# A change to a kernel

A Trainium2 kernel in Tile for eight cores. Each change is traced through the code before it is run; then its result is given, and at the end why.

## The inputs

From the reference program:

~~~python
D_MODEL = 1024
BATCH = 1
SEQ = 512
DEPTH = 2
GRID_W = 64
CTX_LEN = 256
HEAD_DIM = 64
A_HEADS = D_MODEL // 128
A_KV_HEADS = A_HEADS // 4
A_GROUP = A_HEADS // A_KV_HEADS
B_HEADS = D_MODEL // 256
B_VDIM = 2 * HEAD_DIM
A_WIDTH = A_HEADS * HEAD_DIM
B_WIDTH = B_HEADS * B_VDIM
D_MIX = A_WIDTH + B_WIDTH
A_Q = A_HEADS * HEAD_DIM
A_KV = A_KV_HEADS * HEAD_DIM
B_QK = B_HEADS * 2 * HEAD_DIM
B_V = B_HEADS * B_VDIM
COL_SIZES = (A_Q, A_KV, A_KV, B_QK, B_QK, B_V)
D_IN = sum(COL_SIZES)
D_FF = ((8 * D_MODEL // 3 + 127) // 128) * 128
CONV_W = 3
Q_BLOCK = 128
ROPE_THETA = 10000.0
EPS = 1e-6
kernel_name = "hybrid_gqa_diffattn_convffn_dit"
_drawn_inputs = setup_float32
def setup_float32(seed: int = 0) -> dict:
    key = jax.random.key(0)
    ks = jax.random.split(key, 24)
    f32 = jnp.float32
    nrm = lambda k, shape, s: jax.random.normal(k, shape, f32) * s
    return {
        "x": nrm(ks[0], (BATCH, SEQ, D_MODEL), 1.0),
        "c": nrm(ks[1], (BATCH, D_MODEL), 1.0),
        "ctx": nrm(ks[2], (BATCH, CTX_LEN, D_MODEL), 1.0),
        "c_ctx": nrm(ks[3], (D_MODEL,), 1.0),
        "w_ada": nrm(ks[4], (DEPTH, D_MODEL, 6 * D_MODEL), 0.3 * D_MODEL ** -0.5),
        "b_ada": nrm(ks[5], (DEPTH, 6 * D_MODEL), 0.02),
        "g_attn": 1.0 + nrm(ks[6], (DEPTH, D_MODEL), 0.02),
        "w_in": nrm(ks[7], (DEPTH, D_MODEL, D_IN), D_MODEL ** -0.5),
        "g_qa": 1.0 + nrm(ks[8], (DEPTH, HEAD_DIM), 0.02),
        "g_ka": 1.0 + nrm(ks[9], (DEPTH, HEAD_DIM), 0.02),
        "lam_q1": nrm(ks[10], (DEPTH, HEAD_DIM), 0.1),
        "lam_k1": nrm(ks[11], (DEPTH, HEAD_DIM), 0.1),
        "lam_q2": nrm(ks[12], (DEPTH, HEAD_DIM), 0.1),
        "lam_k2": nrm(ks[13], (DEPTH, HEAD_DIM), 0.1),
        "g_sub": 1.0 + nrm(ks[14], (DEPTH, B_VDIM), 0.02),
        "w_o": nrm(ks[15], (DEPTH, D_MIX, D_MODEL), D_MIX ** -0.5),
        "g_ffn": 1.0 + nrm(ks[16], (DEPTH, D_MODEL), 0.02),
        "w_up": nrm(ks[17], (DEPTH, D_MODEL, 2 * D_FF), D_MODEL ** -0.5),
        "conv_w": nrm(ks[18], (DEPTH, CONV_W, 2 * D_FF), CONV_W ** -0.5),
        "conv_b": nrm(ks[19], (DEPTH, 2 * D_FF), 0.02),
        "w_down": nrm(ks[20], (DEPTH, D_FF, D_MODEL), D_FF ** -0.5),
        "g_final": 1.0 + nrm(ks[21], (D_MODEL,), 0.02),
    }
def setup_float32(seed=0):
    import zlib
    import numpy as np
    out = dict(_drawn_inputs(seed))
    spreads = {}
    factors = {'g_attn': 8.0,
     'g_qa': 8.0,
     'g_ka': 8.0,
     'lam_q1': 8.0,
     'lam_k1': 8.0,
     'lam_q2': 4.483,
     'lam_k2': 3.747,
     'g_sub': 8.0,
     'g_ffn': 8.0,
     'conv_b': 8.0,
     'g_final': 2.742}
    for name, (base, spread) in spreads.items():
        noise = np.random.default_rng([zlib.crc32(name.encode()), seed]).standard_normal(out[name].shape)
        drawn = base * np.exp(spread * noise) if base else spread * noise
        out[name] = __import__('jax').numpy.asarray(drawn.astype(out[name].dtype))
    for name, factor in factors.items():
        out[name] = (out[name] * factor).astype(out[name].dtype)
    return out
def setup_inputs():
    return {k: jnp.asarray(v).astype(jnp.bfloat16) for k, v in setup_float32(0).items()}
~~~

## The kernel

This version passes the check below. Parts that the changes do not touch are left out, as marked.

~~~python
import math
import numpy as np
import ml_dtypes
from concourse import mybir
import concourse.bass as bass
BF = mybir.dt.bfloat16
F32 = mybir.dt.float32
HF = mybir.dt.float16
YS = 1.0 / 16
AF = mybir.ActivationFunctionType
ALU = mybir.AluOpType
AX = mybir.AxisListType
G = [list(range(8))]
EPS = 1e-6
D = 1024
NL, NCX = 512, 256
FF = 2816
FS = 352
CT = [(0, 128), (128, 128), (256, 96)]
def input_shard_spec():
    return {}
def _tables():
    ident = np.eye(128, dtype=np.float32)
# ... lines 24 to 33 left out
    rt = np.zeros((128, 128), np.float32)
# ... lines 35 to 43 left out
    col = np.tile(np.arange(64, dtype=np.float32), rows)
# ... lines 45 to 48 left out
    cs = np.stack([np.concatenate([cos, cos], 0), np.concatenate([sin, sin], 0)], 1)
    cs = np.stack([cs, cs * 0.125], 1)
    b = ml_dtypes.bfloat16
    return cb.astype(b), cs.astype(np.float16)
def kernel(tc, ins, outs):
    nc = tc.nc
    out = outs[0]
    V, S, P = nc.vector, nc.scalar, nc.gpsimd
    strict, prev = [False], [None]
    class PE:
        def _do(self, f, a, k):
            i = f(*a, **k)
            if strict[0] and prev[0] is not None:
                tc.add_manual_dep(i.ins, prev[0].ins.name, mybir.DependencyInfo(
                    mybir.DependencyClass.NoSync, mybir.DependencyReason.DATA), reason="order")
            prev[0] = i
            return i
        def matmul(self, *a, **k):
            return self._do(nc.tensor.matmul, a, k)
        def transpose(self, *a, **k):
            return self._do(nc.tensor.transpose, a, k)
    T = PE()
    cbn, csn = _tables()
    cb_d = nc.inline_tensor(cbn, name="cbtab")
    cs_d = nc.inline_tensor(csn, name="cstab")
    pid = nc.sync.partition_id()
    hd = pid // 2
    half = pid & 1
    kvh = pid // 4
    pid_pe = nc.tensor.partition_id()
# ... lines 79 to 83 left out
    with es:
        pool = es.enter_context(tc.sbuf_pool(name="sbuf", bufs=1))
        wk = es.enter_context(tc.sbuf_pool(name="wk", bufs=2))
        pp = es.enter_context(tc.psum_pool(name="ps", bufs=1))
        def sb(name, shape, dt=BF):
            return pool.tile(shape, dt, name=name)
        def tmp(tag, shape, dt=BF, bufs=2):
            n = int(np.prod(shape[1:]))
            tg, full, nb = tag, shape, bufs
            if tag not in ("y", "ss", "pT", "aT", "dg", "dgb", "sm", "nm", "b0", "b8", "bv", "lk", "rl", "nr", "nrc", "nw"):
                if dt == F32:
                    tg, nb, w = "f", 6, 512
                elif n > 512:
                    tg, nb, w = "k", 4, 768
                else:
                    tg, nb, w = "h", 6, 512
                t = wk.tile([128, w], dt, name=tag, tag=tg, bufs=nb)
                v = t[0:shape[0], 0:n]
                if len(shape) == 3:
                    v = v.rearrange("p (a b) -> p a b", a=shape[1])
                return v
            if tag in ("lk", "bv"):
                nb = 1
            return wk.tile(shape, dt, name=tag, tag=tag, bufs=nb)
        bank = pp.tile([128, 8, 512], F32, name="bank")
        nxt = [0, None]
        pinned = set()
        def psum(shape, dt, nb):
            b = nxt[0]
            while b + nb > 8 or any(x in pinned for x in range(b, b + nb)):
                b = 0 if b + nb >= 8 else b + 1
            nxt[0] = (b + nb) % 8
            nxt[1] = set(range(b, b + nb))
            v = bank[0:shape[0], b:b + nb, :].rearrange("p b f -> p (b f)")
            if dt != F32:
                v = v.bitcast(dt)
# ... lines 120 to 122 left out
            return v
        def ps(shape=(128, 512), dt=F32):
            return psum(shape, dt, 1)
        def psb(shape, dt=F32):
            return psum(shape, dt, 2)
        e0 = sb("e0", [128, 8, 4], F32)
# ... lines 129 to 149 left out
        trig = [None]
        def pool_op(i):
            if trig[0] is not None:
                after(i, trig[0], sync=False)
            return i
        def ld(o, i, eng=None):
            return (eng or nc.sync).dma_start(out=o, in_=i)
        def after(x, y, sync=True):
            tc.add_manual_dep(x.ins, y.ins.name, mybir.DependencyInfo(
                mybir.DependencyClass.Sync if sync else mybir.DependencyClass.NoSync, mybir.DependencyReason.DATA), reason="order")
# ... lines 160 to 174 left out
        late = []
        def ldx(t):
            return ld(xt[:, t, :], ins["x"][0, t * 128:(t + 1) * 128, :] if t < 4 else ins["ctx"][0, (t - 4) * 128:(t - 3) * 128, :])
# ... lines 178 to 181 left out
        for t in range(3, 6):
            late.append(ldx(t))
        late.append(ld(rowq[0:2, :].rearrange("p (j d) -> p j d", j=2), ins["g_qa"][:, :].unsqueeze(1).broadcast_to([2, 2, 64])))
        late.append(ld(rowq[2:4, :].rearrange("p (j d) -> p j d", j=2), ins["g_ka"][:, :].unsqueeze(1).broadcast_to([2, 2, 64])))
        win = [dict() for _ in range(2)]
        wtile = {n: sb("w" + n, [128, 8, 192 if n == "v" else 128]) for n in ("ak", "bk", "aq", "bq", "v")}
        def load_win(l):
            d = []
            for nm, off, w in (("bk", 1280 + hd * 128, 128), ("bq", 768 + hd * 128, 128),
                               ("ak", 512 + kvh * 64, 64), ("aq", hd * 128, 128), ("av", 640 + kvh * 64, 64), ("bv", 1792 + hd * 128, 128)):
                if nm == "ak":
                    t = wtile[nm]
                    dst = t[:, :, 0:64]
                elif nm in ("av", "bv"):
                    t = win[l]["v"] = wtile["v"]
                    dst = t[:, :, 0:64] if nm == "av" else t[:, :, 64:192]
                else:
                    t = wtile[nm]
                    dst = t[:]
                win[l][nm] = t
                d.append(ld(dst, ins["w_in"][l, :, bass.ds(off, w)].rearrange("(k p) f -> p k f", p=128)))
                if nm == "ak" and l == 0:
                    pool_op(P.tensor_copy(t[:, :, 64:128], t[:, :, 0:64]))
                elif nm == "ak":
                    d.append(ld(t[:, :, 64:128], ins["w_in"][l, :, bass.ds(off, w)].rearrange("(k p) f -> p k f", p=128)))
            return d
        w0 = load_win(0)
        late += w0[:2]
        cs = sb("cs", [128, 2, 512], HF)
        late.append(ld(cs[:], cs_d[:, 0, :, :]))
        csq = sb("csq", [128, 2, 256], HF)
        late.append(ld(csq[:], cs_d[:, 1, :, bass.ds(half * 256, 256)]))
        late += w0[2:]
        late.append(ld(rowf[0:16, :], ins["g_ffn"][:, :].rearrange("l (k p) -> (l k) p", p=128)))
        late.append(ld(rowf[16:18, :], ins["g_sub"][:, :]))
        wa1t = sb("wa1", [128, 4096])
        wa1 = wa1t[:].rearrange("p (k f) -> p k f", k=8)
        wa2 = wa2t[:].rearrange("p (k f) -> p k f", k=8)
        lamv = sb("lamv", [128, 4, 2, 64])
        for i, n in enumerate(["lam_q1", "lam_k1", "lam_q2", "lam_k2"]):
            late.append(ld(lamv[:, i], ins[n][:, :].flatten().partition_broadcast(128)))
        late.append(ld(wa1, ins["w_ada"][0, :, bass.ds(pid * 512 + 2048, 512)].rearrange("(k p) f -> p k f", p=128)))
        xo = sb("xo", [128, 6, 128])
        late.append(ld(xo[:, 0:4, :], ins["x"][0, :, bass.ds(pid * 128, 128)].rearrange("(t p) f -> p t f", p=128)))
        late.append(ld(xo[:, 4:6, :], ins["ctx"][0, :, bass.ds(pid * 128, 128)].rearrange("(t p) f -> p t f", p=128)))
        crow = sb("crow", [16, 352])
        for l in range(2):
            for gv in range(2):
                b0i = (l * 2 + gv) * 4
                late.append(ld(crow[b0i:b0i + 3, :], ins["conv_w"][l, :, bass.ds(pid * FS + gv * FF, FS)]))
                late.append(ld(crow[b0i + 3:b0i + 4, :], ins["conv_b"][l:l + 1, bass.ds(pid * FS + gv * FF, FS)]))
        wo, wu, wd = [], [], []
        for l in range(2):
# ... lines 235 to 241 left out
        def load_o(l):
            return [ld(wo[l][:], ins["w_o"][l, :, bass.ds(pid * 128, 128)].rearrange("(k p) f -> p k f", p=128))]
        def load_u(l):
            return [ld(wu[l][:, k2 * 4:k2 * 4 + 4, gv, :],
                       ins["w_up"][l, k2 * 512:(k2 + 1) * 512, bass.ds(pid * FS + gv * FF, FS)].rearrange("(k p) f -> p k f", p=128))
                    for gv in range(2) for k2 in range(2)]
        def load_d(l):
            return [ld(wd[l][0:w, i, :], ins["w_down"][l, bass.ds(pid * FS + o, w), :]) for i, (o, w) in enumerate(CT)]
        late += load_o(0) + load_u(0) + load_d(0)
        gfin = sb("gfin", [64, 512])
        ident, blk, rt = cb[:, 0:128], cb[:, 128:256], cb[:, 256:384]
# ... lines 253 to 255 left out
        identh = sb("identh", [128, 128], HF)
# ... lines 257 to 270 left out
        after(act_last, first_tbl, sync=False)
        silv = sil[:].rearrange("p (t k) -> p t k", t=2)
        def nl_tables(behind):
            i = nc.scalar.preload_act_table_set("natural_log_exp_and_others")
            after(i, behind, sync=False)
        nl_tables(act_last)
        def silu_tables(behind):
            i = nc.scalar.preload_act_table_set("silu_and_others")
            after(i, behind, sync=False)
        def warm(n):
            p_ = ps()
            for _ in range(n):
                T.matmul(p_[:], ident, cb[:, 0:512], start=True, stop=True)
        def bcast(dst, src, **kw):
            s = sems.pop(0)
            dst, src = (x if isinstance(x, bass.AP) else x[:] for x in (dst, src))
            n = cc.remote_dma_broadcast_einops(dst, src, remote_sem=s, **kw)
            cc.wait_inc(s, n, acquire=[dst])
            trig[0] = cc.last_trigger
        def ag(dst, src):
            n = len((src if isinstance(src, bass.AP) else src[:]).shape)
            ax = " ".join("abcd"[:n - 1])
            return bcast(dst, src, repeat=f"R p {ax} -> S p R {ax}")
        def ada(w, nj, dst, nm):
            p = ps([128, nj * 2])
            for j in range(nj):
                for k in range(8):
                    T.matmul(p[:, j * 2:j * 2 + 2], w[:, k, j * 128:(j + 1) * 128], silv[:, :, k], start=(k == 0), stop=(k == 7))
            s = sb(nm, [128, nj * 2], F32)
            ev = V.tensor_copy(s[:], p[:])
            ag(dst, s)
            return ev
# ... lines 303 to 313 left out
        mod = sb("mod", [128, 96, 2], F32)
        def mod_in(buf, lo, n):
            V.tensor_tensor(mod[:, lo:lo + n, :], buf[:].rearrange("p r (j t) -> p (r j) t", t=2),
                            bT[:, lo:lo + n].unsqueeze(2).broadcast_to([128, n, 2]), ALU.add)
# ... lines 318 to 320 left out
        shb = [[None, None], [None, None]]
        def mk_sh(l, v, nm):
            t = sb(nm, [128, 8, 2], HF)
            V.tensor_copy(t[:], mod[:, l * 48 + v * 8:l * 48 + v * 8 + 8, :])
            return t
# ... lines 326 to 343 left out
        for nh in range(2):
            ld(gfin[nh * 32:nh * 32 + 32, :], ins["g_final"][nh * 512:nh * 512 + 512].partition_broadcast(32))
        pts = [psb([128, 2, 1024], HF) for _ in range(3)]
        def x_tr(p_, c, t):
            T.transpose(p_[:, c % 2, t * 128:(t + 1) * 128], xnt[t // 2][:, t % 2, c * 128:(c + 1) * 128], identh[:])
        def x_ev(p_, c):
            if c % 8 in (1, 4, 7):
                S.activation(hl0[:, c, :], p_[:, c % 2, 0:512], AF.Identity, scale=gsc0[:, c, 0:1])
                S.activation(hc0[:, c, :], p_[:, c % 2, 512:768], AF.Identity, scale=gsc0[:, c, 1:2])
            else:
                V.tensor_scalar(hl0[:, c, :], p_[:, c % 2, 0:512], gsc0[:, c, 0:1], None, ALU.mult)
                V.tensor_scalar(hc0[:, c, :], p_[:, c % 2, 512:768], gsc0[:, c, 1:2], None, ALU.mult)
# ... lines 356 to 358 left out
        for c in range(6):
            x_ev(pts[c // 2], c)
        pts.append(psb([128, 2, 1024], HF))
        for t in range(6):
            for c in (6, 7):
                x_tr(pts[3], c, t)
        for c in (6, 7):
            x_ev(pts[3], c)
        pr = ps([128, 4], BF)
        T.transpose(pr[:], rowq[:], ident[0:4, 0:4])
        colq = sb("colq", [128, 4], F32)
        V.tensor_copy(colq[:], pr[:])
        gq8 = sb("gq8", [128, 2], F32)
        V.tensor_scalar(gq8[:], colq[:, 0:2], 0.125, None, ALU.mult)
        rtq, rtk, cosq, cosk = [], [], [], []
        def rope_tabs(l):
            gq, gk = colq[:, l:l + 1], colq[:, 2 + l:3 + l]
            a, b_, c_, d_ = sb(f"rtq{l}", [128, 128]), sb(f"rtk{l}", [128, 128]), sb(f"cq{l}", [128, 256], HF), sb(f"ck{l}", [128, 512], HF)
            pool_op(P.tensor_scalar(b_[:], rt, gk, None, ALU.mult))
            pool_op(P.tensor_scalar(d_[:], cs[:, 0], gk, None, ALU.mult))
            pool_op(P.tensor_scalar(a[:], rt, gq, None, ALU.mult))
            pool_op(P.tensor_scalar(c_[:], csq[:, 0], gq, None, ALU.mult))
            rtq.append(a), rtk.append(b_), cosq.append(c_), cosk.append(d_)
        rope_tabs(0)
        kTt = {a: sb("kT" + a, [128, 768], HF) for a in "ab"}
        qTt = {a: sb("qT" + a, [128, 384], HF) for a in "ab"}
        alt = sb("al", [128, 2, 256], HF)
        act = sb("act", [128, 3, 768])
        sdl = xbig[:, 0:4, :].rearrange("p a (b f) -> p (a b) f", b=2)
        sdc = xbig[:, 4:6, :].rearrange("p a (b f) -> p (a b) f", b=4)
        vAB = sb("vAB", [128, 6, 192], HF)
        def qkv_pre(l):
            W = win[l]
            sh = shb[l][0]
            names = ["ak", "bk", "aq", "bq"]
            pb0 = ps([128, 8])
            for i in (1, 3, 0, 2):
                n = names[i]
                for k in range(8):
                    T.matmul(pb0[:, i * 2:i * 2 + 2], W[n][:, k, :], sh[:, k, :], start=(k == 0), stop=(k == 7))
            b0 = tmp("b0", [128, 4, 2], F32)
            V.tensor_copy(b0[:].rearrange("p a t -> p (a t)"), pb0[:])
            b8 = tmp("b8", [128, 2], F32)
            V.tensor_scalar(b8[:], b0[:, 3, :], 0.125, None, ALU.mult)
            return b0, b8
        def qkv(l, hl, hc, hook=None, pre=None):
            last = l == 1
            W = win[l]
            sh = shb[l][0]
            b0, b8 = pre if pre else qkv_pre(l)
            pks, kbs, pins = {}, {}, {}
            pmr = []
            def norms(sq, n, nm):
                pm = psb([128, 768])
                for lo in range(0, n, 512):
                    hi = min(n, lo + 512)
                    T.matmul(pm[:, lo:hi], blk, sq[:, lo:hi], start=True, stop=True)
                lk = tmp(nm, [128, n], F32)
                S.activation(lk[:, 0:n], pm[:, 0:n], AF.Ln, bias=eps_ap)
                S.activation(lk[:, 0:n], lk[:, 0:n], AF.Exp, scale=-0.5)
                return lk
            def rope(a):
                i = 0 if a == "a" else 1
                pk, kb = pks[a], kbs[a]
                prots = [ps([128, 512]), ps([128, 256])]
                pinned.difference_update(pins[a])
                for (lo, n, bi, R, co, si, dst) in (
                        (0, 512, i, rtk[l][:] if a == "a" else rt, cosk[l][:] if a == "a" else cs[:, 0], cs[:, 1], kTt[a]),
                        (512, 256, i + 2, rtq[l][:] if a == "a" else rt, cosq[l][:] if a == "a" else csq[:, 0], csq[:, 1], qTt[a])):
                    prot = prots.pop(0)
                    T.matmul(prot[:], R, kb[:, lo:lo + n], start=True, stop=True)
                    t1 = tmp("t1", [128, 512], F32)
                    t2 = tmp("t2", [128, 512], F32)
                    V.scalar_tensor_tensor(t1[:, 0:n], pk[:, lo:lo + n], b0[:, bi, 0:1], co, ALU.add, ALU.mult)
                    V.tensor_tensor(t2[:, 0:n], prot[:], si, ALU.mult)
                    if a == "a":
                        V.tensor_tensor(t1[:, 0:n], t1[:, 0:n], t2[:, 0:n], ALU.add)
                        V.tensor_tensor(dst[:, 0:n], t1[:, 0:n], pmr[0][:, lo:lo + n], ALU.mult)
                    else:
                        V.tensor_tensor(dst[:, 0:n], t1[:, 0:n], t2[:, 0:n], ALU.add)
            for a in "ba":
                i = 0 if a == "a" else 1
                if a == "a" and last:
                    hook("mid")
                pk = pks[a] = psb([128, 768])
                pins[a] = nxt[1]
                pinned.update(nxt[1])
                for k in range(8):
                    T.matmul(pk[:, 0:512], W[a + "k"][:, k, :], hl[:, k, :], start=(k == 0), stop=(k == 7))
                if a == "a":
                    rope("b")
                    if last:
                        hook("mid2")
                for k in range(8):
                    T.matmul(pk[:, 512:768], W[a + "q"][:, k, :], hl[:, k, bass.ds(half_pe * 256, 256)], start=(k == 0), stop=(k == 7))
                kb = kbs[a] = tmp("kb", [128, 768], HF)
                S.activation(kb[:, 0:512], pk[:, 0:512], AF.Identity, bias=b0[:, i, 0:1])
                S.activation(kb[:, 512:768], pk[:, 512:768], AF.Identity, bias=b0[:, i + 2, 0:1])
                if a == "a":
                    sq = tmp("sqk", [128, 768])
                    S.activation(sq[:, 0:512], pk[:, 0:512], AF.Square, bias=b0[:, 0, 0:1])
                    S.activation(sq[:, 512:768], pk[:, 512:768], AF.Square, bias=b0[:, 2, 0:1])
            m = 256 if last else 384
            def ctx_part(a):
                i = 0 if a == "a" else 1
                pc = ps([128, 384])
                for k in range(8):
                    T.matmul(pc[:, 0:256], W[a + "k"][:, k, :], hc[:, k, :], start=(k == 0), stop=(k == 7))
                if not last:
                    for k in range(8):
                        T.matmul(pc[:, 256:384], W[a + "q"][:, k, :], hc[:, k, bass.ds(half_pe * 128, 128)], start=(k == 0), stop=(k == 7))
                if a == "b":
                    S.activation(kTt[a][:, 512:768], pc[:, 0:256], AF.Identity, bias=b0[:, 1, 1:2])
                    if not last:
                        S.activation(qTt[a][:, 256:384], pc[:, 256:384], AF.Identity, bias=b8[:, 1:2], scale=0.125)
                else:
                    cb_ = tmp("kcb", [128, 384], HF)
                    sc_ = tmp("sqc", [128, 384])
                    S.activation(sc_[:, 0:256], pc[:, 0:256], AF.Square, bias=b0[:, 0, 1:2])
                    V.tensor_scalar(cb_[:, 0:256], pc[:, 0:256], b0[:, 0, 1:2], colq[:, 2 + l:3 + l], ALU.add, ALU.mult)
                    if not last:
                        S.activation(sc_[:, 256:384], pc[:, 256:384], AF.Square, bias=b0[:, 2, 1:2])
                        V.tensor_scalar(cb_[:, 256:384], pc[:, 256:384], b0[:, 2, 1:2], gq8[:, l:l + 1], ALU.add, ALU.mult)
                    lc = norms(sc_, m, "lq")
                    V.tensor_tensor(kTt[a][:, 512:768], cb_[:, 0:256], lc[:, 0:256], ALU.mult)
                    if not last:
                        V.tensor_tensor(qTt[a][:, 256:384], cb_[:, 256:384], lc[:, 256:384], ALU.mult)
            def vbias():
                bv = tmp("bv", [128, 2, 192], F32)
                pbv = ps([128, 2, 192])
                for t in range(2):
                    for k in range(8):
                        T.matmul(pbv[:, t, :], sh[:, k, t:t + 1].broadcast_to([128, 128]), W["v"][:, k, :], start=(k == 0), stop=(k == 7))
                V.tensor_copy(bv[:], pbv[:])
                return bv
            def values(ts):
                for t in ts:
                    pv = ps([128, 2, 192])
                    for j in range(2):
                        tt = t + j
                        for k in range(8):
                            lhs = hl[:, k, tt * 128:(tt + 1) * 128] if tt < 4 else hc[:, k, (tt - 4) * 128:(tt - 3) * 128]
                            T.matmul(pv[:, j, :], lhs, W["v"][:, k, :], start=(k == 0), stop=(k == 7))
                    V.tensor_tensor(vAB[:, t:t + 2, :], pv[:], bvt[0][:, 0 if t < 4 else 1, :].unsqueeze(1).broadcast_to([128, 2, 192]), ALU.add)
            bvt = []
            pmr.append(norms(sq, 768, "lk"))
            if last:
                bvt.append(vbias())
                values([0])
                hook("ctx")
                rope("a")
                values([2])
                strict[0] = False
                ctx_part("b")
            else:
                ctx_part("b")
                rope("a")
            ctx_part("a")
            hb = attend_S(l, "b", 0, 2, 0, None, [0])
            if hook:
                hook(0)
            hb = attend_S(l, "b", 0, 2, 0, hb, [1])
            if not last:
                bvt.append(vbias())
                values([0])
            aTb = attend_T(l, "b", hb, [0], 0)
            ha = attend_S(l, "a", 0, 2, 0, None, [0])
            if not last:
                values([2])
            attend_T(l, "b", hb, [1], 0, aTb)
            ha = attend_S(l, "a", 0, 2, 0, ha, [1])
            values([4])
            aTa = attend_T(l, "a", ha, [0], 0)
            if hook:
                hook(1)
            attend_P(l, "b", aTb, 2, 0, alt)
            attend_T(l, "a", ha, [1], 0, aTa)
            attend_P(l, "a", aTa, 2, 0, alt)
            ag(ra_l[l], alt)
        force = []
        last_exp = [None]
        def attend_S(l, a, q0, nqt, k0, st=None, qts=None):
            kn = 768 - k0
            if st is None:
                st = {}, {}, tmp("sm", [128, 4], F32, 4), tmp("nm", [128, 4], F32, 4)
            pt, dg, sm, nm = st
            for qt in (range(nqt) if qts is None else qts):
                pss = [psb([128, kn]) for _ in range(2)]
                for lo in range(0, kn, 512):
                    hi = min(kn, lo + 512)
                    for j in range(2):
                        r = slice(j * 64, j * 64 + 64)
                        mm = T.matmul(pss[j][:, lo:hi], qTt[a][r, q0 + qt * 128:q0 + (qt + 1) * 128], kTt[a][r, k0 + lo:k0 + hi], start=True, stop=True)
                        if force:
                            after(mm, force.pop(), sync=False)
                for j in range(2):
                    x = qt * 2 + j
                    V.reduce_max(nm[:, x:x + 1], pss[j][:], axis=AX.X, negate=True)
                    pt[j, qt] = tmp("pT", [128, 768], HF, 8)
                    last_exp[0] = S.activation(pt[j, qt][:, 0:kn], pss[j][:], AF.Exp, bias=nm[:, x:x + 1], accum_out=sm[:, x:x + 1])
                V.reciprocal(sm[:, qt * 2:qt * 2 + 2], sm[:, qt * 2:qt * 2 + 2])
                for j in range(2):
                    x = qt * 2 + j
                    if a == "b" and j == 1:
                        dg[j, qt] = tmp("dgb", [128, 128], BF, 2)
                        (P if nqt == 2 else V).tensor_scalar(dg[j, qt][:], ident, sm[:, x:x + 1], nlam[:, l:l + 1], ALU.mult, ALU.mult)
                    else:
                        dg[j, qt] = tmp("dg", [128, 128], HF, 6)
                        (V if a == "a" or nqt == 1 else P).tensor_scalar(dg[j, qt][:], ident, sm[:, x:x + 1], None, ALU.mult)
            return st
        def attend_O(l, a, ptdg, q0, nqt, k0, dst):
            attend_P(l, a, attend_T(l, a, ptdg, range(nqt), k0), nqt, k0, dst)
        def attend_T(l, a, ptdg, qts, k0, aT=None):
            pt, dg = ptdg[0:2]
            nk = 6 - k0 // 128
            if aT is None:
                aT = {j: tmp("aT", [128, 6, 256], HF if a == "a" else BF, 3) for j in range(2 if a == "a" else 1)}
            for qt in qts:
                for j in aT:
                    p_ = psb([128, nk, 128])
                    for i in range(nk):
                        c = i * 128
                        if a == "a":
                            T.matmul(p_[:, i, :], pt[j, qt][:, c:c + 128], dg[j, qt][:], start=True, stop=True)
                        else:
                            T.matmul(p_[:, i, :], pt[0, qt][:, c:c + 128], dg[0, qt][:], start=True, stop=False)
                            T.matmul(p_[:, i, :], pt[1, qt][:, c:c + 128], dg[1, qt][:], start=False, stop=True)
                    o_ = aT[j][:, 0:nk, qt * 128:(qt + 1) * 128]
                    if j == 1:
                        V.tensor_copy(o_, p_[:])
                    else:
                        S.activation(o_, p_[:], AF.Copy)
            return aT
        def attend_P(l, a, aT, nqt, k0, dst):
            qn = nqt * 128
            kts = list(range(k0 // 128, 6))
            nk = len(kts)
            if a == "a":
                po = ps([128, qn])
                for j in range(2):
                    for i, kt in enumerate(kts):
                        T.matmul(po[j * 64:(j + 1) * 64, :], vAB[:, kt, 0:64], aT[j][:, i, 0:qn], start=(i == 0), stop=(i == nk - 1))
                S.activation(dst[:, 0, :], po[:], AF.Copy)
            else:
                po = ps([128, qn])
                for i, kt in enumerate(kts):
                    T.matmul(po[:], vAB[:, kt, 64:192], aT[0][:, i, 0:qn], start=(i == 0), stop=(i == nk - 1))
                sq = tmp("sqd", [128, 256])
                S.activation(sq[:, 0:qn], po[:], AF.Square)
                pm = ps([128, qn])
                T.matmul(pm[:], o128[:], sq[:, 0:qn], start=True, stop=True)
                rs = tmp("rsd", [128, 256], F32)
                S.activation(rs[:, 0:qn], pm[:], AF.Ln, bias=eps_ap)
                last_exp[0] = S.activation(rs[:, 0:qn], rs[:, 0:qn], AF.Exp, scale=-0.5)
                V.scalar_tensor_tensor(dst[:, 1, :], po[:], gsub[:, l:l + 1], rs[:, 0:qn], ALU.mult, ALU.mult)
        def wo_proj(l, buf, o, n, t):
            p_ = ps([128, n])
            for c in range(8):
                h, ab = c % 4, c // 4
                mw = T.matmul(p_[:], wo[l][:, c, :], buf[:, 2 * h:2 * h + 2, ab, :], start=(c == 0), stop=(c == 7))
            V.scalar_tensor_tensor(xres[:, o:o + n], p_[:], own[l][:, 2, t:t + 1], xres[:, o:o + n], ALU.mult, ALU.add)
            return mw
        def send_y(o, n, scale, hdst, sdst, nm):
            sq = tmp("sqy", [128, 512])
            S.activation(sq[:, 0:n], xres[:, o:o + n], AF.Square)
            y = tmp("y", [128, n], HF)
            V.tensor_scalar(y[:], xres[:, o:o + n], scale, None, ALU.mult)
            return lambda: send_b(n, sq, y, hdst, sdst)
        def send_b(n, sq, y, hdst, sdst):
            m = n // 128
            p_ = ps([128, m])
            for t in range(m):
                T.matmul(p_[:, t:t + 1], sq[:, t * 128:(t + 1) * 128], ones[:, 0:1], start=True, stop=True)
            s_ = tmp("ss", [128, m], F32)
            V.tensor_copy(s_[:], p_[:])
            ag(sdst, s_)
            ag(hdst, y)
        I32 = mybir.dt.int32
        def rsqrt_ms(o, ss, p, m):
            x, y, a = (tmp("nw", [128, 4], F32, 6) for _ in range(3))
            x, y, a = x[0:p, 0:m], y[0:p, 0:m], a[0:p, 0:m]
            V.tensor_scalar(x, ss, 1.0 / D, EPS, ALU.mult, ALU.add)
            V.tensor_scalar(y.bitcast(I32), x.bitcast(I32), 1, None, ALU.logical_shift_right)
            V.tensor_scalar(y.bitcast(I32), y.bitcast(I32), -1, 0x5F3759DF, ALU.mult, ALU.add)
            for it in range(3):
                V.tensor_tensor(a, y, y, ALU.mult)
                V.scalar_tensor_tensor(a, a, -0.5, x, ALU.mult, ALU.mult)
                V.scalar_tensor_tensor(o if it == 2 else y, a, 1.5, y, ALU.add, ALU.mult)
        def norm_in(hb, st, n, newton=False, behind=()):
            m = n // 128
            r_ = tmp("nr", [128, 4], F32)
            f_ = V.tensor_reduce(r_[:, 0:m], st[:].rearrange("p r t -> p t r"), axis=AX.X, op=ALU.add)
            rc_ = tmp("nrc", [128, 4], HF)
            if newton:
                rs_ = tmp("nr", [128, 4], F32)
                rsqrt_ms(rs_[:, 0:m], r_[:, 0:m], 128, m)
                V.tensor_scalar(rc_[:, 0:m], rs_[:, 0:m], 1.0 / YS, None, ALU.mult)
            else:
                S.activation(r_[:, 0:m], r_[:, 0:m], AF.Ln, scale=1.0 / D, bias=eps_ap)
                S.activation(rc_[:, 0:m], r_[:, 0:m], AF.Exp, scale=-0.5, bias=epst[:, 1:2])
            p_ = ps([128, n])
            for t in range(m):
                mm = T.matmul(p_[:, t * 128:(t + 1) * 128], rc_[:, t:t + 1].broadcast_to([128, 128]), identh[:], start=True, stop=True)
                if t == 0 and behind:
                    after(mm, behind[0], sync=False)
                    if len(behind) > 1:
                        after(f_, behind[1], sync=False)
            rb_ = tmp("nrb", [128, 512], HF)
            last_exp[0] = S.activation(rb_[:, 0:n], p_[:], AF.Copy)
            for k in range(8):
                i_ = V.tensor_tensor(hb[:, k, :], hb[:, k, :], rb_[:, 0:n], ALU.mult)
            return i_
        def ffn_bias(l):
# ... lines 672 to 682 left out
            return lambda: ffn_bias_b(l, pb0, bf, fx, pin_)
        def ffn_bias_b(l, pb0, bf, fx, pin_):
            pinned.difference_update(pin_)
            for i, (o, w) in enumerate(CT):
# ... lines 687 to 692 left out
            return bf, fx
        def up(l, src, n, t, c0, bf, fx, tiles=(0, 1, 2), mid=None):
            for i in tiles:
                o, w = CT[i]
# ... lines 697 to 722 left out
            def part(c, ts):
                pg = pgs.setdefault(c, None) or psb([128, 2, 512])
                pgs[c] = pg
                for cc_ in range(2):
                    for i in ts:
                        o, w = CT[i]
                        md = T.matmul(pg[:, cc_, 0:n], wd[l][0:w, i, (c + cc_) * 128:(c + cc_ + 1) * 128], act[0:w, i, c0:c0 + n], start=(i == 0), stop=(i == 2))
                return pg, md
# ... lines 731 to 741 left out
        def reduce_in(l, c0, n, rbuf, t):
            p_ = ps([128, n])
            for r_ in range(8):
                mr = T.matmul(p_[:], ident, rbuf[:, r_, :], start=(r_ == 0), stop=(r_ == 7))
            V.scalar_tensor_tensor(xres[:, c0:c0 + n], p_[:], own[l][:, 5, t:t + 1], xres[:, c0:c0 + n], ALU.mult, ALU.add)
            return mr
        hp = tc.high_priority
        pr = ps([128, 18], BF)
        T.transpose(pr[:], rowf[:], ident[0:18, 0:18])
        colf = sb("colf", [128, 18], F32)
        V.tensor_copy(colf[:], pr[:])
        modv = mod[:].rearrange("p (l v c) t -> p l v c t", l=2, v=6)
        own, gsc = [], []
        def late_mod(l):
            o = sb(f"own{l}", [128, 6, 2], F32)
            V.tensor_copy(o[:], modv[:, l, :, bass.ds(pid_v, 1), :].squeeze(2))
            gw = sb(f"gown{l}", [128, 2], F32)
            V.tensor_copy(gw[:, 0:1], cola[:, bass.ds(pid_v + 8 * l, 1)])
            V.tensor_copy(gw[:, 1:2], colf[:, bass.ds(pid_v + 8 * l, 1)])
            g_ = sb(f"gsc{l}_", [128, 2, 2], F32)
            for i, v in enumerate((1, 4)):
                V.tensor_scalar(g_[:, i, :], o[:, v, :], 1.0, gw[:, i:i + 1], ALU.add, ALU.mult)
            V.tensor_scalar(g_[:], g_[:], YS, None, ALU.mult)
            own.append(o)
            gsc.append(g_)
        lam = sb("lam", [128, 2, 2], F32)
        lprod = tmp("lprod", [128, 512], F32)[:, 0:256].rearrange("p (a l d) -> p a l d", a=2, l=2)
        lmv = lamv[:].rearrange("p (a b) l d -> p a b l d", b=2)
        V.tensor_tensor(lprod, lmv[:, :, 0], lmv[:, :, 1], ALU.mult)
        V.reduce_sum(lam[:], lprod, axis=AX.X)
        S.activation(lam[:], lam[:], AF.Exp)
        nlam = sb("nlam", [128, 2], F32)
        lam_init = [0.8 - 0.6 * math.exp(-0.3 * l) for l in range(2)]
        V.tensor_tensor(nlam[:], lam[:, 1, :], lam[:, 0, :], ALU.subtract)
        gsub = sb("gsub", [128, 2], F32)
        for l in range(2):
            V.tensor_scalar(nlam[:, l:l + 1], nlam[:, l:l + 1], -lam_init[l], None, ALU.add)
            V.tensor_scalar(gsub[:, l:l + 1], colf[:, 16 + l:17 + l], 1.0 - lam_init[l], None, ALU.mult)
        xres = sb("xres", [128, 768], F32)
        def hook0(step):
            if step == 0:
                ada(wa1, 4, e1, "se1")
                load_d(1)
                return
            p = psb([128, 768], BF)
            for t in range(6):
                T.transpose(p[:, t * 128:(t + 1) * 128], xo[:, t, :], ident)
            S.activation(xres[:], p[:], AF.Copy)
            ada(wa2, 6, e2, "se2")
            rope_tabs(1)
        qkv(0, hl0, hc0, hook0)
        strict[0] = True
        mod_in(e1, 16, 32)
        shb[0][1] = mk_sh(0, 3, "sh01")
        late_mod(0)
        ac = sb("ac", [128, 2, 128], HF)
        hb = attend_S(0, "b", 256, 1, 512)
        cv = sb("cv", [128, 3, 16], F32)
        wsum = sb("wsum", [128, 3, 4], F32)
        for i, (o, w) in enumerate(CT):
            p = ps([128, 16], BF)
            T.transpose(p[0:w, :], crow[:, o:o + w], ident[0:16, 0:16])
            V.tensor_copy(cv[0:w, i, :], p[0:w, :])
            cvv = cv[0:w, i, :].rearrange("p (g k) -> p g k", k=4)
            V.tensor_reduce(wsum[0:w, i, :], cvv[:, :, 0:3], axis=AX.X, op=ALU.add)
        bf0, fx0 = ffn_bias(0)()
        warm(6)
        with hp():
            wo_proj(0, ra_l[0], 0, 512, 0)
            sy = send_y(0, 512, gsc[0][:, 1, 0:1], h_l[0], st_l[0], "l0")
        aTb = attend_T(0, "b", hb, [0], 512)
        ha = attend_S(0, "a", 256, 1, 512)
        with hp():
            sy()
        aTa = attend_T(0, "a", ha, [0], 512)
        attend_P(0, "b", aTb, 1, 512, ac)
        attend_P(0, "a", aTa, 1, 512, ac)
        ag(ra_c, ac)
# ... lines 820 to 848 left out
        def gate_wd():
            g2r = wa0[:, 4:8, :].bitcast(HF).rearrange("p (h a) (b f) -> p h (a b) f", h=2, b=2)
            for hh in range(2):
                p_ = ps([128, 4, 128])
                for c in range(4):
                    dgt = tmp("dgt", [128, 128], HF)
                    V.tensor_scalar(dgt[:], ident, mod[:, 48 + 40 + hh * 4 + c, 0:1], None, ALU.mult)
                    T.matmul(p_[:, c, :], ones[:], dgt[:], start=True, stop=True)
                S.activation(g2r[:, hh], p_[:], AF.Copy)
            wdg = wd[1].bitcast(HF)
            for i, (o, w) in enumerate(CT):
                pool_op(P.tensor_tensor(wdg[0:w, i, :], wd[1][0:w, i, :], g2r[0:w].rearrange("p a b c -> p (a b c)"), ALU.mult))
            gated.append(wdg)
        bf1, fx1 = fb1()
# ... lines 863 to 868 left out
        syc = []
        def hook1(step):
            if step == "mid":
                with hp():
                    reduce_in(0, 512, 256, rd_c, 1)
                    syc.append(send_y(512, 256, gsc[1][:, 0, 1:2], h_c[1], st_c[1], "c1"))
            elif step == "mid2":
                with hp():
                    syc[0]()
            elif step == "ctx":
                with hp():
                    norm_in(h_c[1], st_c[1], 256)
        qkv(1, h_l[1], h_c[1], hook1, pre1)
        strict[0] = True
        with hp():
            warm(12)
            wo_proj(1, ra_l[1], 0, 512, 0)
            send_y(0, 512, gsc[1][:, 1, 0:1], h_l[2], st_l[2], "l2")()
            xs = sb("xs", [128, 8, 64])
            V.tensor_copy(xs[:].rearrange("p s (u a) -> p s u a", u=4), xres[:, 0:512].rearrange("p (u s a) -> p s u a", u=4, s=8))
            bcast(rrx, xs, rearrange="R p S f -> S p R f")
            warm(6)
            norm_in(h_l[2], st_l[2], 512)
# ... lines 892 to 896 left out
        fin = []
        nxt[0] = (nxt[0] + nxt[0] % 2) % 8
        for q in range(2):
            p_ = ps([64, 512])
            pinned.update(nxt[1])
            for r_ in range(8):
                T.matmul(p_[r_ // 4 * 32:r_ // 4 * 32 + 32, r_ % 4 * 128:r_ % 4 * 128 + 128], rrx[:, r_, q * 32:q * 32 + 32], ident, start=(r_ % 4 == 0), stop=False)
            fin.append(p_)
        sds, pgs = [], {}
        def fpart(q, u, ts):
            if (q, u) not in pgs:
                pgs[q, u] = psb([128, 2, 512])
            pg = pgs[q, u]
            tk = slice((q * 2 + u) * 128, (q * 2 + u + 1) * 128)
            for i in ts:
                w = CT[i][1]
                for nh in range(2):
                    T.matmul(pg[:, nh, :], act[0:w, i, tk], wdg[0:w, i, nh * 512:(nh + 1) * 512], start=(i == 0), stop=(i == 2))
            return pg
# ... lines 916 to 947 left out
~~~

## The check

Each version is built for the chip and then run in the instruction-level simulator with its race detector on. The run must end, and the outputs must be finite and agree with the reference within bounds. A version can fail by a data race, a semaphore race, a deadlock, NaN or inf, wrong values, a read of memory that it has not written, or a refusal by the build. The simulator fills memory that was never written with NaN and refuses most reads of bytes that still belong to an earlier tile. Tile gives a tile its slot at its first write; tiles of one tag take their slots in the order in which the code first writes them, while other ready work may be reordered; a deadlock over slots is found when the kernel is built.

## Change 1, to the kernel above

~~~diff
--- before.py
+++ after.py
@@ -94,7 +94,7 @@
                 if dt == F32:
                     tg, nb, w = "f", 6, 512
                 elif n > 512:
-                    tg, nb, w = "k", 4, 768
+                    tg, nb, w = "k", 6, 768
                 else:
                     tg, nb, w = "h", 6, 512
                 t = wk.tile([128, w], dt, name=tag, tag=tg, bufs=nb)
@@ -207,10 +207,9 @@
             return d
         w0 = load_win(0)
         late += w0[:2]
-        cs = sb("cs", [128, 2, 512], HF)
-        late.append(ld(cs[:], cs_d[:, 0, :, :]))
-        csq = sb("csq", [128, 2, 256], HF)
-        late.append(ld(csq[:], cs_d[:, 1, :, bass.ds(half * 256, 256)]))
+        cs = sb("cs", [128, 2, 768], HF)
+        late.append(ld(cs[:, :, 0:512], cs_d[:, 0, :, :]))
+        late.append(ld(cs[:, :, 512:768], cs_d[:, 1, :, bass.ds(half * 256, 256)]))
         late += w0[2:]
         late.append(ld(rowf[0:16, :], ins["g_ffn"][:, :].rearrange("l (k p) -> (l k) p", p=128)))
         late.append(ld(rowf[16:18, :], ins["g_sub"][:, :]))
@@ -370,15 +369,15 @@
         V.tensor_copy(colq[:], pr[:])
         gq8 = sb("gq8", [128, 2], F32)
         V.tensor_scalar(gq8[:], colq[:, 0:2], 0.125, None, ALU.mult)
-        rtq, rtk, cosq, cosk = [], [], [], []
+        rtabs = []
         def rope_tabs(l):
-            gq, gk = colq[:, l:l + 1], colq[:, 2 + l:3 + l]
-            a, b_, c_, d_ = sb(f"rtq{l}", [128, 128]), sb(f"rtk{l}", [128, 128]), sb(f"cq{l}", [128, 256], HF), sb(f"ck{l}", [128, 512], HF)
-            pool_op(P.tensor_scalar(b_[:], rt, gk, None, ALU.mult))
-            pool_op(P.tensor_scalar(d_[:], cs[:, 0], gk, None, ALU.mult))
-            pool_op(P.tensor_scalar(a[:], rt, gq, None, ALU.mult))
-            pool_op(P.tensor_scalar(c_[:], csq[:, 0], gq, None, ALU.mult))
-            rtq.append(a), rtk.append(b_), cosq.append(c_), cosk.append(d_)
+            m_ = {}
+            for nm, src, col in (("rk", rt, 2 + l), ("dk", ident, 2 + l), ("rq", rt, l), ("dq", ident, l)):
+                m_[nm] = sb(f"{nm}{l}", [128, 128], HF)
+                pool_op(P.tensor_scalar(m_[nm][:], src, colq[:, col:col + 1], None, ALU.mult))
+            rtabs.append(m_)
+        rth = sb("rth", [128, 128], HF)
+        V.tensor_copy(rth[:], rt)
         rope_tabs(0)
         kTt = {a: sb("kT" + a, [128, 768], HF) for a in "ab"}
         qTt = {a: sb("qT" + a, [128, 384], HF) for a in "ab"}
@@ -406,10 +405,9 @@
             W = win[l]
             sh = shb[l][0]
             b0, b8 = pre if pre else qkv_pre(l)
-            pks, kbs, pins = {}, {}, {}
-            pmr = []
+            kbs, rb = {}, {}
             def norms(sq, n, nm):
-                pm = psb([128, 768])
+                pm = ps([128, n]) if n <= 512 else psb([128, 768])
                 for lo in range(0, n, 512):
                     hi = min(n, lo + 512)
                     T.matmul(pm[:, lo:hi], blk, sq[:, lo:hi], start=True, stop=True)
@@ -417,38 +415,40 @@
                 S.activation(lk[:, 0:n], pm[:, 0:n], AF.Ln, bias=eps_ap)
                 S.activation(lk[:, 0:n], lk[:, 0:n], AF.Exp, scale=-0.5)
                 return lk
-            def rope(a):
-                i = 0 if a == "a" else 1
-                pk, kb = pks[a], kbs[a]
-                prots = [ps([128, 512]), ps([128, 256])]
-                pinned.difference_update(pins[a])
-                for (lo, n, bi, R, co, si, dst) in (
-                        (0, 512, i, rtk[l][:] if a == "a" else rt, cosk[l][:] if a == "a" else cs[:, 0], cs[:, 1], kTt[a]),
-                        (512, 256, i + 2, rtq[l][:] if a == "a" else rt, cosq[l][:] if a == "a" else csq[:, 0], csq[:, 1], qTt[a])):
-                    prot = prots.pop(0)
-                    T.matmul(prot[:], R, kb[:, lo:lo + n], start=True, stop=True)
-                    t1 = tmp("t1", [128, 512], F32)
-                    t2 = tmp("t2", [128, 512], F32)
-                    V.scalar_tensor_tensor(t1[:, 0:n], pk[:, lo:lo + n], b0[:, bi, 0:1], co, ALU.add, ALU.mult)
-                    V.tensor_tensor(t2[:, 0:n], prot[:], si, ALU.mult)
-                    if a == "a":
-                        V.tensor_tensor(t1[:, 0:n], t1[:, 0:n], t2[:, 0:n], ALU.add)
-                        V.tensor_tensor(dst[:, 0:n], t1[:, 0:n], pmr[0][:, lo:lo + n], ALU.mult)
-                    else:
-                        V.tensor_tensor(dst[:, 0:n], t1[:, 0:n], t2[:, 0:n], ALU.add)
+            def rope_v(a):
+                kc, ks = tmp("kc", [128, 768], HF), tmp("ks", [128, 768], HF)
+                V.tensor_tensor(kc[:], kbs[a][:], cs[:, 0], ALU.mult)
+                V.tensor_tensor(ks[:], kbs[a][:], cs[:, 1], ALU.mult)
+                rb[a] = kc, ks
+            def rope_p(a, lk=None):
+                kc, ks = rb[a]
+                pr_ = psb([128, 768])
+                m_ = rtabs[l]
+                for lo, hi, r_, d_ in ((0, 512, "rk", "dk"), (512, 768, "rq", "dq")):
+                    r_, d_ = (m_[r_][:], m_[d_][:]) if a == "a" else (rth[:], identh[:])
+                    T.matmul(pr_[:, lo:hi], d_, kc[:, lo:hi], start=True, stop=False)
+                    T.matmul(pr_[:, lo:hi], r_, ks[:, lo:hi], start=False, stop=True)
+                if a == "a":
+                    V.tensor_tensor(kTt[a][:, 0:512], pr_[:, 0:512], lk[:, 0:512], ALU.mult)
+                    V.tensor_tensor(qTt[a][:, 0:256], pr_[:, 512:768], lk[:, 512:768], ALU.mult)
+                else:
+                    S.activation(kTt[a][:, 0:512], pr_[:, 0:512], AF.Copy)
+                    S.activation(qTt[a][:, 0:256], pr_[:, 512:768], AF.Copy)
             for a in "ba":
                 i = 0 if a == "a" else 1
                 if a == "a" and last:
                     hook("mid")
-                pk = pks[a] = psb([128, 768])
-                pins[a] = nxt[1]
-                pinned.update(nxt[1])
+                pk = psb([128, 768])
+                if a == "a":
+                    pinned.update(nxt[1])
+                    pin_ = nxt[1]
                 for k in range(8):
                     T.matmul(pk[:, 0:512], W[a + "k"][:, k, :], hl[:, k, :], start=(k == 0), stop=(k == 7))
                 if a == "a":
-                    rope("b")
+                    rope_p("b")
                     if last:
                         hook("mid2")
+                    pinned.difference_update(pin_)
                 for k in range(8):
                     T.matmul(pk[:, 512:768], W[a + "q"][:, k, :], hl[:, k, bass.ds(half_pe * 256, 256)], start=(k == 0), stop=(k == 7))
                 kb = kbs[a] = tmp("kb", [128, 768], HF)
@@ -458,6 +458,7 @@
                     sq = tmp("sqk", [128, 768])
                     S.activation(sq[:, 0:512], pk[:, 0:512], AF.Square, bias=b0[:, 0, 0:1])
                     S.activation(sq[:, 512:768], pk[:, 512:768], AF.Square, bias=b0[:, 2, 0:1])
+                rope_v(a)
             m = 256 if last else 384
             def ctx_part(a):
                 i = 0 if a == "a" else 1
@@ -479,10 +480,12 @@
                     if not last:
                         S.activation(sc_[:, 256:384], pc[:, 256:384], AF.Square, bias=b0[:, 2, 1:2])
                         V.tensor_scalar(cb_[:, 256:384], pc[:, 256:384], b0[:, 2, 1:2], gq8[:, l:l + 1], ALU.add, ALU.mult)
-                    lc = norms(sc_, m, "lq")
-                    V.tensor_tensor(kTt[a][:, 512:768], cb_[:, 0:256], lc[:, 0:256], ALU.mult)
-                    if not last:
-                        V.tensor_tensor(qTt[a][:, 256:384], cb_[:, 256:384], lc[:, 256:384], ALU.mult)
+                    def fin_():
+                        lc = norms(sc_, m, "lq")
+                        V.tensor_tensor(kTt[a][:, 512:768], cb_[:, 0:256], lc[:, 0:256], ALU.mult)
+                        if not last:
+                            V.tensor_tensor(qTt[a][:, 256:384], cb_[:, 256:384], lc[:, 256:384], ALU.mult)
+                    return fin_
             def vbias():
                 bv = tmp("bv", [128, 2, 192], F32)
                 pbv = ps([128, 2, 192])
@@ -501,35 +504,39 @@
                             T.matmul(pv[:, j, :], lhs, W["v"][:, k, :], start=(k == 0), stop=(k == 7))
                     V.tensor_tensor(vAB[:, t:t + 2, :], pv[:], bvt[0][:, 0 if t < 4 else 1, :].unsqueeze(1).broadcast_to([128, 2, 192]), ALU.add)
             bvt = []
-            pmr.append(norms(sq, 768, "lk"))
             if last:
+                rope_p("a", norms(sq, 768, "lk"))
+                bvt.append(vbias())
+                values([0, 2])
+                hook("ctx")
+                ctx_part("b")
+                fin_ = ctx_part("a")
+                hb = attend_S(l, "b", 0, 2, 0, None, [0])
+                fin_()
+                hook(0)
+                hb = attend_S(l, "b", 0, 2, 0, hb, [1])
+                values([4])
+            else:
+                ctx_part("b")
+                hook("lam")
+                hb = attend_S(l, "b", 0, 2, 0, None, [0])
+                rope_p("a", norms(sq, 768, "lk"))
+                fin_ = ctx_part("a")
+                hook(0)
+                fin_()
+                hb = attend_S(l, "b", 0, 2, 0, hb, [1])
                 bvt.append(vbias())
                 values([0])
-                hook("ctx")
-                rope("a")
-                values([2])
-                strict[0] = False
-                ctx_part("b")
-            else:
-                ctx_part("b")
-                rope("a")
-            ctx_part("a")
-            hb = attend_S(l, "b", 0, 2, 0, None, [0])
-            if hook:
-                hook(0)
-            hb = attend_S(l, "b", 0, 2, 0, hb, [1])
-            if not last:
-                bvt.append(vbias())
-                values([0])
-            aTb = attend_T(l, "b", hb, [0], 0)
             ha = attend_S(l, "a", 0, 2, 0, None, [0])
             if not last:
                 values([2])
+            aTb = attend_T(l, "b", hb, [0], 0)
+            ha = attend_S(l, "a", 0, 2, 0, ha, [1])
+            if not last:
+                values([4])
             attend_T(l, "b", hb, [1], 0, aTb)
-            ha = attend_S(l, "a", 0, 2, 0, ha, [1])
-            values([4])
             aTa = attend_T(l, "a", ha, [0], 0)
-            if hook:
+            if not last:
                 hook(1)
             attend_P(l, "b", aTb, 2, 0, alt)
             attend_T(l, "a", ha, [1], 0, aTa)
@@ -764,21 +771,23 @@
             V.tensor_scalar(g_[:], g_[:], YS, None, ALU.mult)
             own.append(o)
             gsc.append(g_)
-        lam = sb("lam", [128, 2, 2], F32)
-        lprod = tmp("lprod", [128, 512], F32)[:, 0:256].rearrange("p (a l d) -> p a l d", a=2, l=2)
-        lmv = lamv[:].rearrange("p (a b) l d -> p a b l d", b=2)
-        V.tensor_tensor(lprod, lmv[:, :, 0], lmv[:, :, 1], ALU.mult)
-        V.reduce_sum(lam[:], lprod, axis=AX.X)
-        S.activation(lam[:], lam[:], AF.Exp)
-        nlam = sb("nlam", [128, 2], F32)
-        lam_init = [0.8 - 0.6 * math.exp(-0.3 * l) for l in range(2)]
-        V.tensor_tensor(nlam[:], lam[:, 1, :], lam[:, 0, :], ALU.subtract)
-        gsub = sb("gsub", [128, 2], F32)
-        for l in range(2):
-            V.tensor_scalar(nlam[:, l:l + 1], nlam[:, l:l + 1], -lam_init[l], None, ALU.add)
-            V.tensor_scalar(gsub[:, l:l + 1], colf[:, 16 + l:17 + l], 1.0 - lam_init[l], None, ALU.mult)
         xres = sb("xres", [128, 768], F32)
+        nlam, gsub = sb("nlam", [128, 2], F32), sb("gsub", [128, 2], F32)
+        def lambdas():
+            lam = sb("lam", [128, 2, 2], F32)
+            lprod = tmp("lprod", [128, 512], F32)[:, 0:256].rearrange("p (a l d) -> p a l d", a=2, l=2)
+            lmv = lamv[:].rearrange("p (a b) l d -> p a b l d", b=2)
+            V.tensor_tensor(lprod, lmv[:, :, 0], lmv[:, :, 1], ALU.mult)
+            V.reduce_sum(lam[:], lprod, axis=AX.X)
+            S.activation(lam[:], lam[:], AF.Exp)
+            lam_init = [0.8 - 0.6 * math.exp(-0.3 * l) for l in range(2)]
+            V.tensor_tensor(nlam[:], lam[:, 1, :], lam[:, 0, :], ALU.subtract)
+            for l in range(2):
+                V.tensor_scalar(nlam[:, l:l + 1], nlam[:, l:l + 1], -lam_init[l], None, ALU.add)
+                V.tensor_scalar(gsub[:, l:l + 1], colf[:, 16 + l:17 + l], 1.0 - lam_init[l], None, ALU.mult)
         def hook0(step):
+            if step == "lam":
+                return lambdas()
             if step == 0:
                 ada(wa1, 4, e1, "se1")
                 load_d(1)
@@ -789,8 +798,8 @@
             S.activation(xres[:], p[:], AF.Copy)
             ada(wa2, 6, e2, "se2")
             rope_tabs(1)
+        strict[0] = True
         qkv(0, hl0, hc0, hook0)
-        strict[0] = True
         mod_in(e1, 16, 32)
         shb[0][1] = mk_sh(0, 3, "sh01")
         late_mod(0)
@@ -879,7 +888,6 @@
                 with hp():
                     norm_in(h_c[1], st_c[1], 256)
         qkv(1, h_l[1], h_c[1], hook1, pre1)
-        strict[0] = True
         with hp():
             warm(12)
             wo_proj(1, ra_l[1], 0, 512, 0)
~~~

### Trace

1. The hunks in order.
 - `tmp`: tag "k" goes from 4 to 6 slots of 1,536 bytes.
 - Tables: `cs` becomes [128, 2, 768] and absorbs `csq`; two loads are still appended to `late`.
 - `rope_tabs`: four fp16 [128, 128] matrices per layer, `rk`, `dk`, `rq`, `dq`, plus `rth`.
 - `norms`: one bank when n <= 512.
 - `rope` is split into `rope_v` (V) and `rope_p` (T, then V or S); only the "a" `pk` is pinned.
 - `ctx_part("a")` returns `fin_`, called later.
 - The tail of `qkv` is reordered.
 - `lambdas()` moves into `hook0("lam")`.
 - `strict[0]` becomes true before `qkv(0)`, and the change back to false is gone.

2. Space. "k" adds 2 × 1,536 = 3,072 bytes per partition. `cs` is 3,072 against 2,048 + 1,024 before, so zero. The rope tables fall from 256 + 256 + 512 + 1,024 = 2,048 to 4 × 256 = 1,024 per layer, so -2,048 over two layers. `rth` adds 256. The net is +1,280 bytes. The total cannot be formed from the printed lines, and this growth is small.

3. Who writes `cs[:, :, 512:768]`? The source `cs_d[:, 1, :, bass.ds(half * 256, 256)]` is [128, 2, 256], and the destination has that shape. Index 1 of the table is `cs * 0.125`, so the last 256 columns hold the scaled cos and sin of this core's half, as `csq` did. `cs[:, 0]` is [128, 768] and matches `kbs[a][:]`. Both pieces are loaded before any read in the code.

4. Is the rotation still the same function? Before, output d was cos[d]·g[d]·k[d] + sin[d]·Σ rt[e,d]·g[e]·k[e]. Now it is Σ ident[e,d]·g[e]·(k·cos)[e] + Σ rt[e,d]·g[e]·(k·sin)[e]. The gain is a per-partition scalar on the stationary operand's rows, which are the contraction index, in both versions. The old `cosk` carried g at the output index, which the diagonal reproduces. The remaining difference is sin[e] in place of sin[d], equal when rotation partners share an angle. The lines of `_tables` that fix the pairs are left out; a rotation needs one angle per pair, and `np.concatenate([cos, cos], 0)` only repeats the table for the second head.

5. Scale and layer index. For "q", the 0.125 comes from `cs` and g from `dq`, column l; for "k", column 2 + l. `colq` has four columns: q in 0 and 1, k in 2 and 3. For "b", `rth` and `identh` have no gain. `norms(sq, ...)` still squares the biased `pk` of "a", and its result multiplies both parts. The formula agrees.

6. Operands. The Pool operations read `rt`, `ident` and `colq`, all SBUF. Both matmuls of a `rope_p` group are fp16 on both sides. `pr_` spans two banks: 0:512 fills the first and 512:768 lies in the second. Each region gets start=True with stop=False, then start=False with stop=True. Does a start clear another open group? The Trainium skill's PSUM page says the clear covers the 2 KiB bank containing the output; the 0:512 group has ended and the 512:768 group is in another bank. Neither sum is lost.

7. Pins. `pk` of "b" is no longer pinned. Its last reads are the two Identity activations, emitted in the same iteration before any other PSUM allocation, so `hook("mid")` may reuse the banks behind them. `pk` of "a" is pinned across `rope_p("b")` and `hook("mid2")`, then unpinned before its q matmuls. Can something claim its second bank before those are read? Between the unpin and the Square activations there is no `ps` or `psb`; `rope_v` uses SBUF only. Closed.

8. Slots of "k". First writes in order: `kb_b`, `kc_b`, `ks_b`, `kb_a`, `sqk`, `kc_a`, `ks_a`. The first six fill the slots. `ks_a`, the seventh, needs `kb_b`'s slot; its readers are the two `rope_v("b")` multiplies, issued earlier. `kc_b` and `ks_b` are released by `rope_p("b")`, earlier than `kb_a`. At layer 1 the tiles left over are `kc_a`, `ks_a` and `sqk`, all read by then. No later instruction is needed for a release.

9. Slots of attention. All four `attend_S` pieces can precede both second `attend_T` calls. "pT": 2 + 2 + 2 + 2 = 8 of 8. "dg": b gives one per query tile, a gives two, 1 + 1 + 2 + 2 = 6 of 6. "dgb": 2 of 2. "aT": one for b, two for a, 3 of 3. "sm" and "nm": two of four. The context attention that follows waits only on earlier `attend_T` reads. Exactly full, but not over.

10. Deferred `fin_`. `kcb` and `sqc` sit in "h" (6 slots). In layer 0 only `hook(0)` lies between, and `ada` takes no "h" tile. In layer 1 an `attend_S` lies between, which takes none either. `fin_` writes `kTt["a"][:, 512:768]` and, in layer 0, `qTt["a"][:, 256:384]` before the first `attend_S(l, "a", ...)` in both branches. `lc` is [128, m] with m = 384 or 256, and `pm` is one bank. Closed by the call order.

11. Reads of "b". `kTt["b"]` gets 0:512 from `rope_p("b")` and 512:768 from `ctx_part("b")`; both precede its first `attend_S`. In layer 1 `hook("ctx")` normalizes `h_c[1]` before `ctx_part` and before `values([4])`. `vbias` precedes every `values`, and all three pairs of `vAB` are written before the first `attend_P`. `rope_tabs(1)` still runs at `hook(1)` in layer 0.

12. Is `nlam` or `gsub` read before it is written? `hook("lam")` runs before the first `attend_S` of layer 0, which reads `nlam` for `dgb`; `gsub` is read in `attend_P`, later. `colf` and `lamv` are prepared before `qkv(0)`. Both names are bound before the call. `hook1` has no "lam" step and layer 1 never asks for one; its step 0 does nothing.

13. Does strict order close a cycle? Each edge points from a TensorE instruction to the one traced before it. Data, slot and bank dependencies also point backward in the code, as counted in steps 8 and 9. `force.pop()` could only add an edge to something already traced, and no printed line fills `force`. Remote waits keep one order on all cores. PE waits for `wa1` or for arrivals, but the sends they need come from earlier code. No cycle appears.

14. Weighing. No printed line gives a certain fault. The riskiest new access is `rope_p`'s read of `kc` and `ks`, with sin moved before the rotation; its sum agrees given shared pair angles, and its slots are freed by earlier reads. Residual risk lies in the SBUF total, 1,280 bytes higher, and in the left-out `_tables` lines. The forecast is a pass.

Verdict before the run: it passes the check (chance of passing: 83 in 100).

### Result

The version passed the check.

## Why change 1 passed

A near version read memory that it had not written, or went out of bounds:

~~~text
concourse.bass_interp.WorkerFailure: Worker process crashed during simulation: 1 (exit code 1), 2 (exit code 1), 3 (exit code 1), 4 (exit code 1), 5 (exit code 1), 6 (exit code 1), 7 (exit code 1), 8 (exit code 1)
Worker 1 raised RuntimeError: Attempt to read data for sbuf tensor nlam_374 (id: 85) accessed memory that's uninitialized
(The other workers' errors are in this exception's `raised`, and on stderr.)
~~~

From that version to this one:

~~~diff
--- before.py
+++ after.py
@@ -519,4 +519,5 @@
             else:
                 ctx_part("b")
+                hook("lam")
                 hb = attend_S(l, "b", 0, 2, 0, None, [0])
                 rope_p("a", norms(sq, 768, "lk"))
@@ -786,6 +787,7 @@
                 V.tensor_scalar(gsub[:, l:l + 1], colf[:, 16 + l:17 + l], 1.0 - lam_init[l], None, ALU.mult)
         def hook0(step):
+            if step == "lam":
+                return lambdas()
             if step == 0:
-                lambdas()
                 ada(wa1, 4, e1, "se1")
                 load_d(1)
~~~

The change moves the making of `nlam` and `gsub` from straight-line code before `qkv(0, hl0, hc0, hook0)` into `lambdas()`, called from inside `qkv`. This is where it could most easily have broken: the first `attend_S(l, "b", 0, 2, 0, None, [0])` of layer 0 already reads `nlam[:, l:l + 1]` when it builds `dgb`. The line `hook("lam")` stands just before that call and, with `if step == "lam": return lambdas()`, puts the writes ahead of the read. `gsub` is read only in `attend_P`, later.

The near version called `lambdas()` under `if step == 0:`. `hook(0)` comes after that first `attend_S`, so the `dgb` scaling was traced before any write of `nlam`. Its message says so: `nlam_374` "accessed memory that's uninitialized". Tracking by tile cannot make a reader wait for a write that the code issues later. The deciding rule, that a read must follow the write in code order, comes from the code and the message.

The new rotation keeps its sum: gain and `rt` act on the contraction index, and `cs[:, :, 512:768]` is loaded from the table scaled by 0.125.

On a chip. No chip run of this version is shown, and a pass in the simulator leaves that open.

The trace in hindsight. The forecast was right. Step 12 decided it: it names `hook("lam")` ahead of the first layer-0 reader of `nlam`, the fault of the near version. One clause of step 9 is too narrow: the context attention does not wait only on `attend_T` reads, since its three `aT` tiles take slots that the earlier `attend_P` matmuls free; those are earlier in the code too, so the step's conclusion stands. Recounted: 3,072 - 2,048 + 256 = 1,280 bytes in step 2, seven "k" tiles over six slots in step 8, and 8, 6, 2 and 3 in step 9 all stand. Step 4 rested on left-out lines of `_tables` for the angle pairs, and step 13 on a guess about peers' order. The pass settles for the simulator that space sufficed, no cycle arose and the rotation agreed with the reference.

To carry over. When a change moves the making of a shared tile from straight-line code into a hook called inside a function, list every reader of that tile and check that the hook's call stands before the first of them, since a hook one call later leaves that read on unwritten memory.
